# A change to a kernel

A Trainium2 kernel in Tile. Each change is traced through the code before it is run; then its result is given, and at the end why.

## The inputs

From the reference program:

~~~python
D_MODEL = 1024
BATCH = 1
SEQ = 512
DEPTH = 1
PLE_DIM = 256
CHUNK = 128
A_GROUPS = 8
A_GROUP_DIM = D_MODEL // A_GROUPS
A_WIDTH = A_GROUPS * A_GROUP_DIM
B_HEADS = 8
B_QK_DIM = 64
B_V_DIM = 2 * B_QK_DIM
B_QK_WIDTH = B_HEADS * 2 * B_QK_DIM
B_WIDTH = B_HEADS * B_V_DIM
Q_BLOCK = 128
ROPE_THETA = 10000.0
LN_EPS = 1e-5
RMS_EPS = 1e-5
DEEPNORM_ALPHA = (2 * DEPTH) ** 0.25
DEEPNORM_BETA = (8 * DEPTH) ** -0.25
IN_SIZES = (A_WIDTH, A_WIDTH, A_WIDTH, B_QK_WIDTH, B_QK_WIDTH, B_WIDTH, B_WIDTH, D_MODEL, D_MODEL)
IN_WIDTH = sum(IN_SIZES)
IN_OFFSETS = tuple(int(o) for o in np.cumsum(IN_SIZES)[:-1])
B_V_OFFSET = 3 * A_WIDTH + 2 * B_QK_WIDTH
kernel_name = "hybrid_gmlp_diffattn_gated_deepnorm"
_drawn_inputs = setup_inputs
def setup_inputs(seed: int = 0) -> dict:
    key = jax.random.key(seed)
    ks = jax.random.split(key, 24)
    f32 = jnp.float32
    nrm = lambda k, shape, scale: jax.random.normal(k, shape, f32) * scale
    x = nrm(ks[0], (BATCH, SEQ, D_MODEL), 1.0)
    p = nrm(ks[1], (DEPTH, BATCH, SEQ, PLE_DIM), 1.0)
    offset = jax.random.randint(ks[2], (BATCH, 1), 0, 1024, dtype=jnp.int32)
    positions = offset + jnp.arange(SEQ, dtype=jnp.int32)[None, :]
    w_in = nrm(ks[3], (DEPTH, D_MODEL, IN_WIDTH), D_MODEL ** -0.5)
    w_in = w_in.at[:, :, B_V_OFFSET:B_V_OFFSET + B_WIDTH].multiply(DEEPNORM_BETA)
    a_ln_g = 1.0 + nrm(ks[4], (DEPTH, A_WIDTH), 0.05)
    a_ln_b = nrm(ks[5], (DEPTH, A_WIDTH), 0.02)
    a_w_s = nrm(ks[6], (DEPTH, A_GROUPS, CHUNK, CHUNK), CHUNK ** -0.5)
    a_b_s = 1.0 + nrm(ks[7], (DEPTH, A_GROUPS, CHUNK), 0.1)
    b_lam_q1 = nrm(ks[8], (DEPTH, B_QK_DIM), 0.1)
    b_lam_k1 = nrm(ks[9], (DEPTH, B_QK_DIM), 0.1)
    b_lam_q2 = nrm(ks[10], (DEPTH, B_QK_DIM), 0.1)
    b_lam_k2 = nrm(ks[11], (DEPTH, B_QK_DIM), 0.1)
    b_subln_g = 1.0 + nrm(ks[12], (DEPTH, B_V_DIM), 0.05)
    w_branch_a = nrm(ks[13], (DEPTH, A_WIDTH, D_MODEL), A_WIDTH ** -0.5 * DEEPNORM_BETA)
    w_branch_b = nrm(ks[14], (DEPTH, B_WIDTH, D_MODEL), B_WIDTH ** -0.5 * DEEPNORM_BETA)
    w_out = nrm(ks[15], (DEPTH, D_MODEL, D_MODEL), D_MODEL ** -0.5 * DEEPNORM_BETA)
    w_ple = nrm(ks[16], (DEPTH, PLE_DIM, D_MODEL), PLE_DIM ** -0.5 * DEEPNORM_BETA)
    w_ple_gate = nrm(ks[17], (DEPTH, D_MODEL, D_MODEL), D_MODEL ** -0.5)
    ln_g = 1.0 + nrm(ks[18], (DEPTH, D_MODEL), 0.05)
    ln_b = nrm(ks[19], (DEPTH, D_MODEL), 0.02)
    return {"x": x, "p": p, "positions": positions, "w_in": w_in,
            "a_ln_g": a_ln_g, "a_ln_b": a_ln_b, "a_w_s": a_w_s, "a_b_s": a_b_s,
            "b_lam_q1": b_lam_q1, "b_lam_k1": b_lam_k1, "b_lam_q2": b_lam_q2, "b_lam_k2": b_lam_k2,
            "b_subln_g": b_subln_g, "w_branch_a": w_branch_a, "w_branch_b": w_branch_b,
            "w_out": w_out, "w_ple": w_ple, "w_ple_gate": w_ple_gate,
            "ln_g": ln_g, "ln_b": ln_b}
def setup_inputs(seed=0):
    import zlib
    import numpy as np
    out = dict(_drawn_inputs(seed))
    spreads = {}
    factors = {'a_ln_g': 36.242,
     'a_ln_b': 64.0,
     'a_b_s': 8.0,
     'b_lam_q1': 7.441,
     'b_lam_k1': 24.402,
     'b_lam_q2': 38.399,
     'b_lam_k2': 12.436,
     'b_subln_g': 21.502,
     'ln_b': 2.847}
    for name, (base, spread) in spreads.items():
        noise = np.random.default_rng([zlib.crc32(name.encode()), seed]).standard_normal(out[name].shape)
        drawn = base * np.exp(spread * noise) if base else spread * noise
        out[name] = __import__('jax').numpy.asarray(drawn.astype(out[name].dtype))
    for name, factor in factors.items():
        out[name] = (out[name] * factor).astype(out[name].dtype)
    return out
~~~

## The kernel

This version passes the check below. Parts that the changes do not touch are left out, as marked.

~~~python
import heapq
import math
from contextlib import ExitStack
import numpy as np
import concourse.bass as bass
import concourse.tile as tile
from concourse import mybir
from concourse._compat import with_exitstack
from concourse.masks import make_identity
F32 = mybir.dt.float32
F32R = mybir.dt.float32r
BF16 = mybir.dt.bfloat16
I32 = mybir.dt.int32
AF = mybir.ActivationFunctionType
OP = mybir.AluOpType
AX = mybir.AxisListType
P = 128
D = 1024
T = 512
KT = D // P
NT = T // P
NH = 8
DK = 64
HALF = DK // 2
PLE = 256
ALPHA = 2.0 ** 0.25
LAM_INIT = 0.2
EPS = 1e-5
BIG = 1e30
WARM = 9
GATE = 6
ASK = 14
# ... lines 33 to 39 stand in the diff
COMBINE = (10, 10, 13, 11)
TURN = (23, 24, 32, 27)
VALUES = (34, 36, 41, 41)
TAIL = (2, 14, 26, 44)
# ... lines 44 to 62 stand in the diff
RESIDUE = (30, 18)
def two_pi_parts():
    rest, parts = 2.0 * math.pi, []
    for bits in (5, 1, 7, 7):
        e = math.floor(math.log2(rest)) - bits + 1
        q = math.floor(rest / 2.0 ** e) * 2.0 ** e
        parts.append(q)
        rest -= q
    parts.append(float(np.float32(rest)))
    return parts
def feature_units(off, n):
    return [("f", [off + g * P + c for c in range(P)]) for g in range(n)]
# ... lines 75 to 86 stand in the diff
UA, VA, ZA, QO, KO, VO, ZB, GA, GB = (i * D for i in range(9))
QUARTERS = {"11": (0, 1), "21": (2, 3), "12": (4, 5), "22": (6, 7)}
CHAINS = (("a", "11"), ("c", "21"), ("a", "12"), ("b", "22"), ("a", "22"), ("b", "12"), ("a", "21"))
READY = ("11", "21", 0, "22", 1, 2, 3)
MAKING = ((0, "begin", "11"), (2, "begin", "22"), (0, "add", "12"), (2, "add", "12"),
          (1, "begin", 0), (1, "add", "22"), (3, "begin", 1), (3, "add", "21"))
def plan():
    units, steps, made_of = [], [], {}
    def add(name, w, us):
        for u in us:
            steps.append((name, len(units), "", None))
            units.append((w, u))
    def quad(name, w, us):
        first, last = len(units), {}
        units.extend((w, u) for u in us)
        for chain, quarter in CHAINS:
            for j in range(2):
                steps.append((name, first + QUARTERS[quarter][j], chain, last.get((chain, j))))
                last[chain, j] = len(steps) - 1
    def ready_quad(name, w, us):
        first = len(units)
        units.extend((w, u) for u in us)
        for what in READY:
            for j in range(2):
                unit = ("sum", what, j) if isinstance(what, int) else first + QUARTERS[what][j]
                steps.append((name, unit, "xy"[j], None))
        for q, us in QUARTERS.items():
            made_of[q] = [first + u for u in us]
# ... lines 115 to 126 stand in the diff
    quad("gb", "in", token_units(GB))
    quad("pg", "pg", token_units(0))
    add("ple", "ple", [("p", 1), ("p", 0)])
    ready_quad("wb", "b", token_units(0))
    add("wa", "a", token_units(0))
    add("out", "out", token_units(0))
    return units, steps, made_of
UNITS, STEPS, MADE_OF = plan()
FOLLOWS = {step[3]: i for i, step in enumerate(STEPS) if step[3] is not None}
def pack(ws):
    out = np.empty((len(UNITS), P, 1024), np.float32)
    for i, (w, u) in enumerate(UNITS):
        a = ws[w]
        if u[0] == "f":
            cols = u[1]
            if cols[-1] - cols[0] == P - 1:
                s = a[:, cols[0]:cols[0] + P]
            else:
                s = a[:, cols]
            out[i] = s.reshape(KT, P, P).transpose(1, 0, 2).reshape(P, 1024)
# ... lines 147 to 155 left out
def bcast(ap, n, parts=P):
    return bass.AP(tensor=ap.tensor, offset=ap.offset, ap=[[0, parts], [1, n]])
@with_exitstack
def hybrid_layer(ctx: ExitStack, tc: tile.TileContext, a, out: bass.AP):
    nc = tc.nc
    pe, dve, act, pool, sp = nc.tensor, nc.vector, nc.scalar, nc.gpsimd, nc.sync
    ctx.enter_context(tc.manual_schedule())
    consts = ctx.enter_context(tc.tile_pool(name="consts", bufs=1))
    wraw = ctx.enter_context(tc.tile_pool(name="wraw", bufs=3))
    wsp = ctx.enter_context(tc.tile_pool(name="wsp", bufs=4))
    big = ctx.enter_context(tc.tile_pool(name="big", bufs=1))
    psum = ctx.enter_context(tc.tile_pool(name="psum", bufs=1, space=bass.MemoryType.PSUM))
    dram = ctx.enter_context(tc.tile_pool(name="dram", bufs=1, space=bass.MemoryType.DRAM))
    def pbank(tag, bufs):
        return psum.tile([P, T], F32, tag=tag, name=f"ps_{tag}", bufs=bufs)
    def pp():
        return pbank("pp", 3)
    def main_banks():
        return [pp(), pp(), pp(), pbank("tx", 1)]
# ... lines 175 to 178 left out
    def later(n, fn, *args):
        clock[1] += 1
        heapq.heappush(agenda, (clock[0] + n, clock[1], fn, args))
# ... lines 182 to 191 left out
    def three(ps, s_h, s_l, m_h, m_l, first, last, read_within=False):
        product(ps, s_h, m_h, first, False, read_within)
# ... lines 194 to 198 left out
    def cut(h, l, x, alone=False):
        if alone:
            dve.tensor_copy(h, x)
        else:
            act.activation(h, x, AF.Copy)
        dve.tensor_tensor(out=l, in0=x, in1=h.bitcast(F32), op=OP.subtract)
    sums = []
    wsd = dram.tile([4, 2, P, 1024], F32, name="wsd")
    def weights(unit):
        return W[unit] if isinstance(unit, int) else wsd[unit[1], unit[2]]
    def make_sums(at):
        def step(n, what, of, j):
            source = weights(("sum", of, j) if isinstance(of, int) else MADE_OF[of][j])
            if what == "add":
                pool.dma_start(out=wsd[n, j], in_=source, accum_op=OP.add, max_dma_last_dim=4096)
            else:
                sp.dma_start(out=wsd[n, j], in_=source)
        for i, (n, what, of) in enumerate(MAKING):
            for j in range(2):
                later(at[i] + 12 * j, step, n, what, of, j)
    def load(u, pieces=1, first=sp):
# ... lines 220 to 228 left out
        n = 1024 // pieces
        raw[u] = r
        for j in range(pieces):
            queue = sp if j else first
            queue.dma_start(out=r[:, j * n:(j + 1) * n], in_=weights(unit)[:, j * n:(j + 1) * n])
            yield
    def follow(u):
        if u in FOLLOWS:
            raw[FOLLOWS[u]] = raw[u]
            pool.dma_start(out=raw[u], in_=W[STEPS[FOLLOWS[u]][1]], accum_op=OP.add)
# ... lines 239 to 243 left out
    def prep(u, pieces=1):
        if u < len(STEPS) and u not in split:
            run(load(u))
            h, l = parts_of(u)
            n = 1024 // pieces
            for j in range(pieces):
# ... lines 250 to 253 left out
    def spread(u, high=HIGH[0], low=LOW[0]):
# ... lines 255 to 257 left out
        def high_part():
            act.activation(h, raw[u], AF.Copy)
        def low_part():
            dve.tensor_tensor(out=l, in0=raw[u], in1=h.bitcast(F32), op=OP.subtract)
# ... lines 262 to 264 left out
    def next_unit(name):
# ... lines 266 to 273 left out
        return split.pop(u)
    def next_pair(name, i):
# ... lines 276 to 282 left out
        def ask(at, v, fits=lambda chain: True):
            if v < len(STEPS) and fits(STEPS[v][2]):
                later(at, lambda: run(load(v)))
        for v in range(u + 4, u + 8):
            ask(1, v, lambda chain: chain in ("x", "y"))
        within = [bool(v < len(STEPS) and STEPS[v][2]) for v in range(u, u + 6)]
        ask(1 if within[2] else 20, u + 6)
        ask(9, u + 5, lambda chain: chain != "b" and chain != "c")
        ask(12, u + 7, lambda chain: chain != "a" and (chain or within[4]))
        for j, at in enumerate(SPLITS.get(name, SPLITS[""])):
            spread(u + 2 + j, *(BEHIND if i == 5 and j and name != "wb" else at))
        return split.pop(u), split.pop(u + 1)
# ... lines 295 to 297 left out
    def feature_group(ps, name, mh, ml):
        h, l = next_unit(name)
        for k in range(KT):
            s = slice(k * P, (k + 1) * P)
            three(ps, h[:, s], l[:, s], mh[:, k, :], ml[:, k, :], k == 0, k == KT - 1)
    def token_chunk(banks, name, sh, sl):
        for k in range(KT):
# ... lines 305 to 307 left out
            for t in range(NT):
                ts = slice(t * P, (t + 1) * P)
                three(banks[t], sh[:, k, ts], sl[:, k, ts], h[:, m], l[:, m], k == 0, k == KT - 1)
    zeros = big.tile([P, T], BF16, name="zeros", tag="Y")
# ... lines 312 to 315 left out
    xh = big.tile([P, KT, T], F32R, name="xh", tag="X0")
    xl = big.tile([P, KT, T], F32R, name="xl", tag="X1")
    xr = big.tile([P, KT, T], F32, name="xr", tag="U")
    arrive = [load(u, 2, sp if u else act) for u in range(3)]
    next(arrive[0])
    for k in range(KT):
        sp.dma_start(out=xr[:, k, :], in_=a["xT"][k * P:(k + 1) * P, :])
# ... lines 323 to 328 left out
    pool.affine_select(out=mask[:, T - P:], in_=mask[:, T - P:], compare_op=OP.is_ge, fill=-BIG,
                       base=0, pattern=[[-1, P]], channel_multiplier=1)
# ... lines 331 to 338 left out
    lamv = consts.tile([P, 4, DK], F32, name="lamv")
    def load_constants():
        sp.dma_start(out=g08, in_=a["subln_g"].rearrange("a p -> p a"))
        for i, n in enumerate(("q1", "k1", "q2", "k2")):
            sp.dma_start(out=lamv[:, i, :], in_=bcast(a["lam_" + n], DK))
    attn = ExitStack()
    ap_ = attn.enter_context(tc.tile_pool(name="attn", bufs=1))
    v = ap_.tile([P, NT, D], F32, name="v")
    def small(shape, name, bufs=6):
        return consts.tile(shape, F32, name=name, tag=name, bufs=bufs)
    def rope_tables():
        pos = ap_.tile([P, P], I32, name="pos", tag="m", bufs=6)
        ang = ap_.tile([P, P], F32, name="ang", tag="m", bufs=6)
        n = ap_.tile([P, P], F32, name="nn", tag="m", bufs=6)
        made = [ap_.tile([P, P], F32, name="made", tag="m", bufs=6) for _ in range(2)]
        spread_out = dram.tile([2, P, P], F32, name="tables")
        magic = 1.5 * 2.0 ** 23
        near = float(np.float32(2 * math.pi))
        def ask_positions():
            pool.dma_start(out=invf, in_=a["invf"])
            for c in range(NT):
                pool.dma_start(out=pos[c * HALF:(c + 1) * HALF, :],
                             in_=bcast(a["pos"][:, c * P:(c + 1) * P], P, HALF))
# ... lines 362 to 364 left out
        def reduce(parts):
            dve.tensor_scalar(out=n, in0=ang, scalar1=1.0 / (2 * math.pi), scalar2=magic,
                              op0=OP.mult, op1=OP.add)
            dve.tensor_scalar(out=n, in0=n, scalar1=magic, scalar2=None, op0=OP.subtract)
            for c in parts:
                dve.scalar_tensor_tensor(out=ang, in0=n, scalar=-c, in1=ang, op0=OP.mult, op1=OP.add)
        def sines():
            pi32 = float(np.float32(math.pi))
            dve.tensor_scalar(out=ang, in0=ang, scalar1=pi32, scalar2=-pi32, op0=OP.min, op1=OP.max)
            dve.scalar_tensor_tensor(out=n, in0=ang, scalar=-1.0, in1=ang, op0=OP.mult, op1=OP.max)
            act.activation(made[0], ang, AF.Sin)
            act.activation(made[1], n, AF.Sin, bias=halfpi[:, 0:1], scale=-1.0)
        def put():
            for i, t in enumerate(made):
                act.dma_start(out=spread_out[i], in_=t)
# ... lines 380 to 386 stand in the diff
        angles()
        reduce(two_pi_parts())
        yield
        reduce((near, float(np.float32(2 * math.pi - near))))
        sines()
        later(TABLES[0], put)
        later(TABLES[1], get)
        yield
    tables = rope_tables()
    next(tables)
    cuts = [prep(u, 2) for u in range(3)]
    for k in range(KT):
        cut(xh[:, k, :], xl[:, k, :], xr[:, k, :], k == 0)
# ... lines 400 to 406 left out
    def lam_dots():
        junk = small([P, DK], "junk", 1)
        for i in range(2):
            dve.tensor_tensor(out=junk, in0=lamv[:, 2 * i, :], in1=lamv[:, 2 * i + 1, :], op=OP.mult)
            dve.tensor_reduce(out=lamd[:, i:i + 1], in_=junk, axis=AX.X, op=OP.add)
# ... lines 412 to 414 left out
    def lam():
        dve.tensor_tensor(out=neglam, in0=lame[:, 1:2], in1=lame[:, 0:1], op=OP.subtract)
        dve.tensor_scalar(out=neglam, in0=neglam, scalar1=-LAM_INIT, scalar2=None, op0=OP.add)
    tmp = []
    def pairs(turn):
        one, two = [pp(), pp()], [pp(), pbank("tx", 1)]
        return (one, two)[not turn], (one, two)[turn], [pbank("sc", 2) for _ in range(2)]
    def of_parts(h, l, k0, t0):
        def at(t, k):
            ts = slice(t0 + t * P, t0 + (t + 1) * P)
            return h[:, k0 + k, ts], l[:, k0 + k, ts]
        return at
    def of_sum(parts, c):
        def at(t, k):
            ts = slice(t * P, (t + 1) * P)
            return parts[0][:, c, k, ts], parts[1][:, c, k, ts]
        return at
    def operands(h, l, parts):
        s1, s2, n4, s3 = parts if callable(parts[0]) else [of_sum(parts, c) for c in range(4)]
        return (of_parts(h, l, 0, 0), of_parts(h, l, 4, 0), s1, n4, s2, s3, of_parts(h, l, 4, 2 * P))
    def quad(name, left, banks, place, done, last=None):
        X, Y, Z = banks
        kept = {}
        def keep(key, bank):
            kept[key] = tmp[0](key[0])
            act.activation(kept[key], bank, AF.Copy)
        def block(c, t, first, second, op, spare):
            z = place(c, t)
            z = spare if z is None else z
            dve.tensor_tensor(out=z, in0=first, in1=second, op=op)
# ... lines 445 to 447 left out
        def after2(t):
            s1 = kept.pop(("s1", t))
            block(0, t, X[t], s1, OP.add, s1)
# ... lines 451 to 455 left out
        def block_of_6(t):
            s2 = kept.pop(("s2", t))
            block(1, t, Z[t], s2, OP.subtract, s2)
        def after7(t):
            s5 = kept.pop(("s5", t))
            block(1, 2 + t, s5, Y[t], OP.subtract, s5)
        def after4(t):
            z = place(0, 2 + t)
            done(0, 2 + t, tmp[0]("z") if z is None else z, Y[t])
        steps = ((Y, True, after1), (X, True, after2), (Z, True, after5), (Z, False, None),
                 (Y, False, after6), (Y, False, after7), (Y, False, after4))
        for i, (bank, first, after) in enumerate(steps):
            w = next_pair(name, i)
            if i == 6 and last:
                last()
            for t in range(2):
                for k in range(4):
                    h, l = w[k // 2]
                    m = slice((k % 2) * T, (k % 2 + 1) * T)
# ... lines 475 to 481 stand in the diff
        def quarter(k, t):
            return source[:, k:k + 2, t * 2 * P:(t + 1) * 2 * P]
        def piece(kp, j):
            x11, x12 = quarter(2 * kp, 0), quarter(4 + 2 * kp, 0)
            x21, x22 = quarter(2 * kp, 1), quarter(4 + 2 * kp, 1)
            op, x, y = ((OP.subtract, x21, x22), (OP.subtract, made.get(0), x11),
                        (OP.add, made.get(1), x12), (OP.subtract, x11, x21))[j]
            m, h, l = (tile_of(i, j, kp) for i in range(3))
            made[j] = m
            dve.tensor_tensor(out=m, in0=x, in1=y, op=op)
            def store(i, part):
                act.dma_start(out=store_to[i, 2 * j + kp],
                              in_=part.rearrange("p a b -> p (a b)").bitcast(F32))
            def high():
                act.activation(h, m, AF.Copy)
                store(0, h)
            def low():
                dve.tensor_tensor(out=l, in0=m, in1=h.bitcast(F32), op=OP.subtract)
                later(5, store, 1, l)
            later(steps[0], high)
            later(steps[1], low)
# ... lines 503 to 509 stand in the diff
            m.append(ap_.tile([P, T], F32, name="m", tag="m", bufs=6))
            dve.tensor_tensor(out=m[-1], in0=bank, in1=table, op=OP.mult)
        def join():
# ... lines 513 to 547 stand in the diff
                feature_group(bank, name, xh, xl)
            later(at[2 * i], turn, bank, cs)
# ... lines 550 to 556 stand in the diff
        def out_of():
            for i, bank in enumerate(banks):
                act.activation(yb[0][:, 2 * p + i, :], bank, AF.Silu)
        later(at, out_of)
    def attention(p, begin, stretch=1.0):
        todo = {}
        def scores(h, i):
            n = (i + 1) * P
            q, k0, k1 = stacks["q", h], stacks["k", h], stacks["kx", h]
            sc = [pbank("sc", 2) for _ in range(2)]
            for m in range(2):
                for o, kk in enumerate((k0, k1)):
# ... lines 569 to 575 stand in the diff
                                         accum_out=st[:, m:m + 1])
                if m == 0:
                    dve.tensor_scalar(out=st[:, 0:1], in0=st[:, 0:1], scalar1=-math.log(T),
                                      scalar2=None, op0=OP.add)
                act.activation(pr[m][:, :n], pr[m][:, :n], AF.Exp, bias=st[:, m:m + 1], scale=-1.0,
                               accum_out=st[:, 2 + m:3 + m])
            todo[h, i] = pr, st
# ... lines 583 to 596 stand in the diff
        def transposes(h, i):
            n = (i + 1) * P
            ad = todo[h, i]
            tr = pbank("tr", 1)
            for j in range(i + 1):
                pe.transpose(tr[:, j * P:(j + 1) * P], ad[:, j * P:(j + 1) * P], ident)
            at = ap_.tile([P, T], F32, name="at", tag="at", bufs=2)
            act.activation(at[:, :n], tr[:, :n], AF.Copy)
            todo[h, i] = at
        def values(h, i):
            at = todo.pop((h, i))
            if i == 0:
                todo["po", h] = pbank("po", 1)
            po = todo["po", h]
            for j in range(i + 1):
                pe.matmul(po[:, i * P:(i + 1) * P], at[:, j * P:(j + 1) * P],
# ... lines 613 to 619 stand in the diff
            dve.tensor_scalar(out=on, in0=on, scalar1=2.0 ** 64, scalar2=-2.0 ** 64, op0=OP.min, op1=OP.max)
            sq = ap_.tile([P, NT, P], F32, name="sq", tag="at", bufs=2)
            act.activation(sq, on, AF.Square, scale=2.0 ** -8)
            todo["sq", h] = on, sq
        def norm(h):
            on, sq = todo["sq", h]
            ss = small([P, NT], "ss", 2)
            f = small([P, NT], "f", 2)
            ok = small([P, NT], "ok", 2)
            dve.tensor_reduce(out=ss, in_=sq, axis=AX.X, op=OP.add)
            dve.tensor_scalar(out=ok, in0=ss, scalar1=2.0 ** 112, scalar2=None, op0=OP.is_lt)
            dve.tensor_scalar(out=ss, in0=ss, scalar1=2.0 ** 112, scalar2=2.0 ** 16 / P,
                              op0=OP.min, op1=OP.mult)
            dve.tensor_scalar(out=ss, in0=ss, scalar1=EPS, scalar2=None, op0=OP.add)
            pool.tensor_tensor(out=f, in0=ss, in1=mhalf[:, :NT], op=OP.pow)
            pool.tensor_tensor(out=f, in0=f, in1=ok, op=OP.mult)
            todo["f", h] = f
        def scale(h):
            on, _ = todo["sq", h]
            f = todo.pop(("f", h))
            pool.tensor_tensor(out=on, in0=on, in1=f[:, :, None].to_broadcast([P, NT, P]), op=OP.mult)
        def turned(h):
            on, _ = todo.pop(("sq", h))
            tr = pbank("tx" if h < NH - 1 else "tr", 1)
            for i in range(NT):
# ... lines 645 to 647 left out
        at = begin
        for hd in range(2):
            h = 2 * p + hd
            for i in range(NT):
                n = round(at)
# ... lines 653 to 656 left out
                at += PERIOD[i] * stretch
            n += VALUES[NT - 1]
            for d, fn in zip(TAIL, (squares, norm, scale, turned)):
                later(n + d, fn, h)
    later(LAMBDAS[0], load_constants)
    for n, fn in zip(LAMBDAS[1:], (lam_dots, lam_exps, lam)):
        later(n, fn)
    xsy = big.tile([P, 2, 2, 4, 2 * P], F32R, name="xsy", tag="Y")
    pieces = {}
    def sums_of_x(at, steps):
# ... lines 667 to 669 left out
        def place(j, kp, part):
            if j % 2 == 0:
                return xsy[:, j // 2, part, 2 * kp:2 * kp + 2, :]
            i = 4 * (j // 2) + 2 * kp + part
            tag, bufs = (("p0", 3), ("p1", 3), ("at", 2))[i // 3]
            pieces[j, kp, part] = ap_.tile([P, 2, 2 * P], F32R, name="piece", tag=tag, bufs=bufs)
            return pieces[j, kp, part]
        def piece(j, kp):
            if kp == 0 and j < 2:
                raws[j] = ap_.tile([P, 2, 2, 2 * P], F32, name="raw", tag="kq"[j], bufs=3)
            x11, x12 = quarter(2 * kp, 0), quarter(4 + 2 * kp, 0)
            x21, x22 = quarter(2 * kp, 1), quarter(4 + 2 * kp, 1)
            m, other = (raws[i][:, kp] if i in raws else None for i in ((0, 1), (1, 0), (1, 0), (0, 1))[j])
            op, x, y = ((OP.subtract, x21, x22), (OP.subtract, other, x11),
                        (OP.add, m, x12), (OP.subtract, x11, x21))[j]
            dve.tensor_tensor(out=m, in0=x, in1=y, op=op)
            h, l = place(j, kp, 0), place(j, kp, 1)
            def high():
                act.activation(h, m, AF.Copy)
            def low():
# ... lines 690 to 706 stand in the diff
            if j % 2 == 0:
                return tuple(xsy[:, j // 2, part, k, ts] for part in range(2))
            return tuple(pieces[j, k // 2, part][:, k % 2, ts] for part in range(2))
        return at
    sums[:] = [lambda: ap_.tile([P, 1024], F32, name="wa", tag="kx", bufs=3)]
    sums_of_x(SUMS_OF_X, (4, 9))
    first_kq = main_banks()
    for k in range(KT):
        if k % 2 == 0:
            h, l = next_unit("kq")
# ... lines 717 to 725 stand in the diff
            run(load(u + j))
    yb = []
    def place_yb():
        yb.append(big.tile([P, NH, T], F32, name="yb", tag="Y"))
    def place_v(c, t):
        return v[:, t, c * T:(c + 1) * T]
    def v_done(c, t, z, source):
# ... lines 733 to 750 stand in the diff
        rope("k", p)
# ... lines 752 to 779 stand in the diff
    post = ctx.enter_context(tc.tile_pool(name="post", bufs=1))
    sums[:] = [lambda: post.tile([P, 1024], F32, name="wa", tag="wa", bufs=3)]
    tmp[0] = lambda name: post.tile([P, T], F32, name=name, tag="t", bufs=6)
    def sum_tiles():
        return [post.tile([P, 4, 4, 2 * P], F32R, name=n, tag=tag) for n, tag in (("xsh", "P0"), ("xsl", "P1"))]
    xs = sum_tiles()
    of_x = operands(xh, xl, xs)
    load_first_sums("va")
    def load_sum(parts, source, c):
# ... lines 789 to 796 stand in the diff
    aux = post.tile([P, 2, 8, P], F32, name="aux", tag="R")
    wsT, bst = aux[:, 0], aux[:, 1]
    def mask_ws():
        pool.affine_select(out=wsT, in_=wsT, compare_op=OP.is_ge, fill=0.0, base=0,
                           pattern=[[0, 8], [1, P]], channel_multiplier=-1)
    later(190, sp.dma_start, wsT, a["wsT"])
    later(215, sp.dma_start, ga_t, bcast(a["a_ln_g"], D))
    later(240, sp.dma_start, ba_t, bcast(a["a_ln_b"], D))
    later(265, sp.dma_start, bst.rearrange("p g t -> p (g t)"), bcast(a["a_b_s"], D))
    later(290, mask_ws)
    za_groups(range(HELD, KT), lambda: tmp[0]("sz"))
    def rstd_of(st):
        mv = small([P, 2], "mv")
        dve.bn_aggr(out=mv, in_=st)
        dve.tensor_scalar(out=mv[:, 1:2], in0=mv[:, 1:2], scalar1=EPS, scalar2=None, op0=OP.add)
        rs = small([P, 1], "rs")
        pool.tensor_tensor(out=rs, in0=mv[:, 1:2], in1=mhalf[:, 0:1], op=OP.pow)
        return mv, rs
    def va_done(c, t, z, source):
        act.activation(z, source, AF.Gelu)
    def va_norm(t):
        st = small([P, 2, 6], "vst", 4)
        z = va[:, t, :]
        for c in range(2):
            dve.bn_stats(out=st[:, c, :], in_=va[:, t, c * T:(c + 1) * T])
        mv, rs = rstd_of(st)
        def centre():
            dve.scalar_tensor_tensor(out=z, in0=z, scalar=mv[:, 0:1], in1=ga_t,
                                     op0=OP.subtract, op1=OP.mult)
        def shift():
            dve.scalar_tensor_tensor(out=z, in0=z, scalar=rs[:, 0:1], in1=ba_t,
                                     op0=OP.mult, op1=OP.add)
        later(8, centre)
        later(16, shift)
    def spatial(g):
        sa = pbank("tr" if g % 2 else "po", 1)
        for t in range(NT):
            pe.matmul(sa[:, t * P:(t + 1) * P], va[:, t, g * P:(g + 1) * P], wsT[:, g, :],
                      start=True, stop=True)
        def gated():
            y = ua[:, g, :]
            y2 = tmp[0]("y")
            dve.tensor_tensor(out=y2.rearrange("p (n t) -> p n t", n=NT),
                              in0=sa.rearrange("p (n t) -> p n t", n=NT),
                              in1=bst[:, None, g, :].to_broadcast([P, NT, P]), op=OP.add)
# ... lines 842 to 844 left out
    for t in range(NT):
        later(NORM[t], va_norm, t)
    for g in range(KT):
        later(SPATIAL[0] + SPATIAL[1] * g, spatial, g)
    gates = {n: dram.tile([NT, 2, P, T], F32, name=f"gate_{n}") for n in ("ga", "gb")}
    def gate_done(name):
        def done(c, t, z, source):
            act.activation(z, source, AF.Sigmoid)
            sp.dma_start(out=gates[name][t, c], in_=z)
        return done
    quad("ga", of_x, pairs(False), lambda c, t: None, gate_done("ga"))
    quad("gb", of_x, pairs(True), lambda c, t: None, gate_done("gb"))
    phl = []
    def load_p():
        phl.append(post.tile([P, 2, 2, T], F32R, name="phl", tag="R"))
        for k in range(2):
            pt = tmp[0]("pt")
            sp.dma_start(out=pt, in_=a["pT"][k * P:(k + 1) * P, :])
            later(40 + 12 * k, cut, phl[0][:, 0, k, :], phl[0][:, 1, k, :], pt)
    later(64, load_p)
    base = post.tile([P, NT, D], F32, name="base", tag="V")
    def embedding_gate(c, t, z, source):
        act.activation(z, source, AF.Sigmoid)
    quad("pg", of_x, pairs(False), lambda c, t: base[:, t, c * T:(c + 1) * T], embedding_gate)
    gate = {}
    def load_gate(name, c, t):
        gate[name, c, t] = tmp[0]("gate")
        sp.dma_start(out=gate[name, c, t], in_=gates[name][t, c])
    def embed(c, t, bank):
        z = base[:, t, c * T:(c + 1) * T]
        dve.tensor_tensor(out=z, in0=bank, in1=z, op=OP.mult)
    def residue(c, t):
        z = base[:, t, c * T:(c + 1) * T]
        x = tmp[0]("x")
        sp.dma_start(out=x, in_=a["x"][t * P:(t + 1) * P, c * T:(c + 1) * T])
        later(20, lambda: dve.scalar_tensor_tensor(out=z, in0=x, scalar=ALPHA, in1=z,
                                                   op0=OP.mult, op1=OP.add))
    ybh = big.tile([P, KT, T], F32R, name="ybh", tag="X0")
    ybl = big.tile([P, KT, T], F32R, name="ybl", tag="X1")
# ... lines 884 to 888 left out
    banks = other_banks(), [tx, pp(), pp(), pp()]
    for i, (g, half) in enumerate([(g, 0) for g in range(KT)] + [(g, 1) for g in range(4, KT)]):
        later(CUT_YB[0] + CUT_YB[1] * i, cut_yb, g, half)
    for i, c in enumerate((0, 2, 1, 3)):
        later(4 + 22 * i, load_sum, ys, ysd, c)
    for c in (1, 0):
        h, l = next_unit("ple")
        for t in range(NT):
            ts = slice(t * P, (t + 1) * P)
            for k in range(2):
                m = slice(k * T, (k + 1) * T)
                three(banks[c][t], phl[0][:, 0, k, ts], phl[0][:, 1, k, ts], h[:, m], l[:, m], k == 0, k == 1)
            later(1, embed, c, t, banks[c][t])
    ya = []
    def cut_ya(g):
        cut(ya[0][:, g, :], ya[1][:, g, :], ua[:, g, :])
    def begin_ya():
        ya.extend(post.tile([P, KT, T], F32R, name=n, tag=tag) for n, tag in (("yah", "P0"), ("yal", "P1")))
        for g in range(KT):
            later(CUT_YA[0] + CUT_YA[1] * g, cut_ya, g)
    mb = []
    def place_b(c, t):
        if not mb:
            mb.append(big.tile([P, NT, D], F32, name="mb", tag="Y"))
        return mb[0][:, t, c * T:(c + 1) * T]
    def mb_done(c, t, z, source):
        dve.tensor_tensor(out=z, in0=source, in1=gate.pop(("gb", c, t)), op=OP.mult)
    def load_gates_b(c, t, tag):
        two = post.tile([P, 2, T], F32, name="two", tag=tag)
        gate["gb", c, t], gate["gb", c, t + 1] = two[:, 0, :], two[:, 1, :]
        sp.dma_start(out=two, in_=gates["gb"][t:t + 2, c].rearrange("t p n -> p t n"))
    for i, (c, t) in enumerate(((0, 0), (1, 0), (1, 2), (0, 2))):
        later(GATES_B[i], load_gates_b, c, t, "gb"[i % 2])
# ... lines 922 to 924 left out
    lg = post.tile([P, D], F32, name="lg", tag="g")
# ... lines 926 to 935 left out
    def merge_turn(c, t, m):
        bank = pp() if c else pbank("sc", 2)
        for j in range(4):
            pe.transpose(bank[:, j * P:(j + 1) * P], m[:, j * P:(j + 1) * P], ident)
        at = slice(4 * c, 4 * c + 4), slice(t * P, (t + 1) * P)
# ... lines 941 to 944 left out
    for c in range(2):
        banks = main_banks() if c else other_banks()
# ... lines 947 to 966 left out
    banks = other_banks()
# ... lines 968 to 971 left out
    for t in range(NT):
        ts = slice(t * P, (t + 1) * P)
        n = T if t < NT - 1 else T // 2
        for j in range(T // n):
            bank = pp()
# ... lines 977 to 1022 left out
~~~

## The check

Each version is built for the chip and then run in the instruction-level simulator with its race detector on. The run must end, and the outputs must be finite and agree with the reference within bounds. A version can fail by a data race, a semaphore race, a deadlock, NaN or inf, wrong values, a read of memory that it has not written, or a refusal by the build. The simulator fills memory that was never written with NaN and refuses most reads of bytes that still belong to an earlier tile. Tile gives a tile its slot at its first write; tiles of one tag take their slots in the order in which the code first writes them, while other ready work may be reordered; a deadlock over slots is found when the kernel is built.

## Change 1, to the kernel above

~~~diff
--- before.py
+++ after.py
@@ -33,7 +33,8 @@
 EARLY_ASK = ("k", "q", "zb")
 HIGH = (2,)
 LOW = (12,)
-ROPE = (2, 6, 8, 14, 18, 24)
+ROPE = (2, 6, 8, 14, 18)
+STACK = (14, 4)
 BEGIN = 14
 STRETCH = 1.0
 PERIOD = (13, 16, 20, 23)
@@ -44,19 +45,20 @@
 NORM = (4, 50, 148, 172)
 SPLITS = {"wb": ((4, 7), (13, 16)), "": ((1, 4), (8, 12))}
 BEHIND = (8, 14)
+GELU = 22
+SILU = (20,)
 SPATIAL = (222, 22)
 MAKE = (2, 26, 146, 170, 290, 314, 440, 490)
 TABLES = (30, 44)
-TURN_K = (8, 11, 14, 17, 20, 26, 30, 66)
-TURN_Q = (36, 40, 44, 48, 54, 118, 122, 142)
-LAMBDAS = (110, 240, 268, 330)
-FIRST_GATE = 120
-SWAP = 116
-SUMS_OF_X = (60, 66, 76, 82, 126, 132, 190, 200)
-STORES = ((130, 6), (142, 6), (200, 6), (250, 6))
+TURN_K = (8, 11, 14, 17, 20, 26, 30)
+TURN_Q = (36, 40, 44, 48, 54, 60, 64)
+LAMBDAS = (130, 280, 316, 376)
+FIRST_GATE = 168
+SUMS_OF_X = (60, 66, 76, 82, 112, 118, 98, 104)
 SUMS_OF_Y = (90, 120, 150, 180, 250, 268, 286, 304)
-XS = (4, 26)
-HELD = 2
+XS = (2, 8, 30, 13)
+EARLY = 1
+HELD = 3
 CUT_YB = (2, 6)
 CUT_YA = (4, 6)
 GATES_B = (14, 40, 62, 126)
@@ -75,12 +77,8 @@
 def rope_units(off, pair):
     out = []
     for a in range(2):
-        cols = []
-        for hd in range(2):
-            for m in range(2):
-                base = off + (2 * pair + hd) * P + m * DK + a * HALF
-                cols += list(range(base, base + HALF))
-        out.append(("f", cols))
+        first = off + 2 * pair * P + a * HALF
+        out.append(("f", [first + u * DK + r for r in range(HALF) for u in range(4)]))
     return out
 def token_units(off):
     return [("t", off + c * T, kk) for c in range(2) for kk in range(4)]
@@ -115,12 +113,13 @@
     cols = [c for _, u in rope_units(KO, 0) + rope_units(QO, 0) for c in u]
     add("kq", "in", [("c", cols, kk) for kk in range(4)])
     add("zb", "in", feature_units(ZB, 2))
+    add("ua", "in", feature_units(UA, EARLY))
     quad("v", "in", token_units(VO))
     for p in range(1, 4):
         add("k", "in", rope_units(KO, p))
         add("q", "in", rope_units(QO, p))
         add("zb", "in", feature_units(ZB + 2 * p * P, 2))
-    add("ua", "in", feature_units(UA, KT))
+    add("ua", "in", feature_units(UA + EARLY * P, KT - EARLY))
     add("za", "in", feature_units(ZA, 8))
     quad("va", "in", token_units(VA))
     quad("ga", "in", token_units(GA))
@@ -380,7 +379,7 @@
         def get():
             for i, (queue, t) in enumerate(((sp, sn), (pool, cs))):
                 for u in range(4):
-                    queue.dma_start(out=t[u * HALF:(u + 1) * HALF, :].rearrange("f (c j) -> f c j", c=NT),
+                    queue.dma_start(out=t[u:P:4, :].rearrange("f (c j) -> f c j", c=NT),
                                    in_=spread_out[i].rearrange("(c f) j -> f c j", c=NT))
         ask_positions()
         yield
@@ -475,7 +474,6 @@
                     three(bank[t], *left[i](t, k), h[:, m], l[:, m], first and k == 0, k == 3, True)
                 if after:
                     later(1, after, t)
-    xsd = dram.tile([2, 8, P, T], F32, name="xsd")
     ysd = dram.tile([2, 8, P, T], F32, name="ysd")
     def sums_of(source, store_to, tile_of, at, steps):
         made = {}
@@ -503,7 +501,7 @@
         for i, n in enumerate(at):
             later(n, piece, i // 4, i % 4)
     stacks = {}
-    def rope(name, p, banks=None, at=None, swaps=10):
+    def rope(name, p, banks=None, at=None, stack=STACK):
         A, B = banks or (pp(), pp())
         m, parts = [], []
         def turn(bank, table):
@@ -513,35 +511,26 @@
             pool.tensor_tensor(out=m[0], in0=m[0], in1=m[3], op=OP.subtract)
             pool.tensor_tensor(out=m[2], in0=m[2], in1=m[1], op=OP.add)
         def high():
+            parts.append(ap_.tile([P, 4, T], F32R, name="hl", tag="hl"))
             for j in range(2):
-                h = ap_.tile([P, T], F32R, name=f"h{j}", tag=f"h{j}")
-                act.activation(h, m[2 * j], AF.Copy)
-                parts.append(h)
+                act.activation(parts[0][:, j, :], m[2 * j], AF.Copy)
         def low():
+            hl = parts[0]
             for j in range(2):
-                l = ap_.tile([P, T], F32R, name=f"l{j}", tag=f"l{j}")
-                pool.tensor_tensor(out=l, in0=m[2 * j], in1=parts[j].bitcast(F32), op=OP.subtract)
-                parts.append(l)
-        def stack(swaps):
+                pool.tensor_tensor(out=hl[:, 3 - j, :], in0=m[2 * j], in1=hl[:, j, :].bitcast(F32),
+                                   op=OP.subtract)
             for hd in range(2):
-                s = ap_.tile([P, 2, T], F32R, name=name, tag=name, bufs=3)
-                stacks[name, 2 * p + hd] = s
-                for b, src in enumerate((parts[0], parts[1], parts[2], parts[3])):
-                    for i in range(2):
-                        u = 2 * hd + i
-                        queue = pool if name == "q" and p == 0 and i else sp
-                        queue.dma_start(out=s[b * HALF:(b + 1) * HALF, i, :].bitcast(F32),
-                                           in_=src[u * HALF:(u + 1) * HALF, :].bitcast(F32))
-            if name == "k":
-                for hd in range(2):
-                    later(swaps + 10 * hd, swap, 2 * p + hd)
-        def swap(h):
-            s = ap_.tile([P, 2, T], F32R, name="kx", tag="kx", bufs=3)
-            stacks["kx", h] = s
-            k = stacks["k", h]
-            for b in range(2):
-                sp.dma_start(out=s[b * DK:(b + 1) * DK, :, :].bitcast(F32),
-                             in_=k[(1 - b) * DK:(2 - b) * DK, :, :].bitcast(F32))
+                later(stack[0] + stack[1] * hd, get, hd)
+        def get(hd):
+            h = 2 * p + hd
+            for n in ("k", "kx") if name == "k" else ("q",):
+                s = ap_.tile([P, 2, T], F32R, name=n, tag=n, bufs=3)
+                stacks[n, h] = s
+                for i in range(2):
+                    rows = parts[0][2 * hd + i:P:4]
+                    if n == "kx":
+                        rows = rows[:, ::-1]
+                    sp.dma_start(out=s[:, i, :].bitcast(F32), in_=rows.bitcast(F32))
         at = at or ROPE[:2] + ROPE
         for i, bank in enumerate((A, B)):
             if not banks:
@@ -550,7 +539,6 @@
             later(at[2 * i + 1], turn, bank, sn)
         for n, fn in zip(at[4:], (join, high, low)):
             later(n, fn)
-        later(at[7], stack, swaps)
     def gate_b(p, banks, at):
         for bank in banks:
             feature_group(bank, "zb", xh, xl)
@@ -569,7 +557,9 @@
                     pe.matmul(sc[m][:, :n], q[:, m, i * P:(i + 1) * P], kk[:, m, :n],
                               start=o == 0, stop=o == 1)
             pr = [ap_.tile([P, T], F32, name=f"p{m}", tag=f"p{m}", bufs=3) for m in range(2)]
-            st = small([P, 4], "st")
+            if i == 0:
+                todo["st", h] = small([P, NT, 4], "sth", 2)
+            st = todo["st", h][:, i, :]
             for m in range(2):
                 dve.tensor_tensor_reduce(out=pr[m][:, :n], in0=sc[m][:, :n], in1=mask[:, T - n:],
                                          scale=-(DK ** -0.5), scalar=3e38, op0=OP.add, op1=OP.min,
@@ -583,14 +573,11 @@
         def combine(h, i):
             n = (i + 1) * P
             pr, st = todo[h, i]
-            if i == 0:
-                todo["r0", h] = small([P, NT], "r0h", 2)
             r1 = small([P, 1], "r1")
             dve.reciprocal(out=r1, in_=st[:, 3:4])
             rho = small([P, 1], "rho")
             dve.tensor_scalar(out=rho, in0=r1, scalar1=st[:, 2:3], scalar2=neglam[:, 0:1],
                               op0=OP.mult, op1=OP.mult)
-            dve.reciprocal(out=todo["r0", h][:, i:i + 1], in_=st[:, 2:3])
             dve.scalar_tensor_tensor(out=pr[0][:, :n], in0=pr[1][:, :n], scalar=rho[:, 0:1],
                                      in1=pr[0][:, :n], op0=OP.mult, op1=OP.add)
             todo[h, i] = pr[0]
@@ -613,7 +600,8 @@
                           v[:, j, h * P:(h + 1) * P], start=j == 0, stop=j == i)
         def squares(h):
             po = todo.pop(("po", h))
-            r0 = todo.pop(("r0", h))
+            r0 = small([P, NT], "r0h", 2)
+            dve.reciprocal(out=r0, in_=todo.pop(("st", h))[:, :, 2])
             on = ap_.tile([P, NT, P], F32, name="on", tag="on")
             dve.tensor_tensor(out=on, in0=po.rearrange("p (i d) -> p i d", i=NT),
                               in1=r0[:, :, None].to_broadcast([P, NT, P]), op=OP.mult)
@@ -690,17 +678,8 @@
                 dve.tensor_tensor(out=l, in0=m, in1=h.bitcast(F32), op=OP.subtract)
             later(steps[0], high)
             later(steps[1], low)
-        def store(j, part):
-            act.dma_start(out=xsd[part, 2 * j:2 * j + 2].rearrange("e p t -> p e t"),
-                         in_=xsy[:, j // 2, part].rearrange("p (e a) t -> p e (a t)", e=2).bitcast(F32))
-        def store_piece(j, kp, part):
-            act.dma_start(out=xsd[part, 2 * j + kp],
-                         in_=pieces[j, kp, part].rearrange("p a b -> p (a b)").bitcast(F32))
         for i, n in enumerate(at):
             later(n, piece, i // 2, i % 2)
-        for j, (n, apart) in enumerate(STORES):
-            for i in range(2 if j % 2 == 0 else 4):
-                later(n + apart * i, *((store, j, i) if j % 2 == 0 else (store_piece, j, i // 2, i % 2)))
     def of_piece(j):
         def at(t, k):
             ts = slice(t * P, (t + 1) * P)
@@ -717,9 +696,18 @@
         for i, bank in enumerate(first_kq):
             s = slice((k % 2) * T + i * P, (k % 2) * T + (i + 1) * P)
             three(bank, h[:, s], l[:, s], xh[:, k, :], xl[:, k, :], k == 0, k == KT - 1)
-    rope("k", 0, first_kq[:2], TURN_K, SWAP)
+    rope("k", 0, first_kq[:2], TURN_K)
     rope("q", 0, first_kq[2:], TURN_Q)
     gate_b(0, (pbank("tr", 1), pbank("po", 1)), FIRST_GATE)
+    ua = big.tile([P, KT, T], F32, name="ua", tag="U")
+    def ua_out(g, bank):
+        act.activation(ua[:, g, :], bank, AF.Copy)
+    def ua_groups(groups):
+        for g in groups:
+            bank = pp()
+            feature_group(bank, "ua", xh, xl)
+            later(2, ua_out, g, bank)
+    ua_groups(range(EARLY))
     def load_first_sums(name):
         u = min(u for u in range(len(STEPS)) if STEPS[u][0] == name)
         for j in range(2):
@@ -733,18 +721,10 @@
         if source is not z:
             act.activation(z, source, AF.Copy)
     tmp.append(lambda name: ap_.tile([P, T], F32, name=name, tag="m", bufs=6))
-    later(FIRST_GATE - 1, place_yb)
+    later(FIRST_GATE - 24 * EARLY - 1, place_yb)
     quad("v", operands(xh, xl, [of_piece(j) for j in range(4)]),
          ([pp(), pp()], [pbank("sc", 2) for _ in range(2)], [pp(), pbank("tx", 1)]), place_v, v_done)
     sums.clear()
-    ua = big.tile([P, KT, T], F32, name="ua", tag="U")
-    def ua_out(g, bank):
-        act.activation(ua[:, g, :], bank, AF.Copy)
-    def ua_groups(groups):
-        for g in groups:
-            bank = pp()
-            feature_group(bank, "ua", xh, xl)
-            later(2, ua_out, g, bank)
     make_sums(MAKE)
     for p in range(1, 4):
         attention(p - 1, BEGIN)
@@ -752,28 +732,38 @@
         rope("q", p)
         gate_b(p, (pp(), pp()), GATE)
     attention(3, BEGIN, STRETCH)
+    parts_of_y = []
     def of_rope(i, j, kp):
         if kp:
             return post.tile([P, 2, 2 * P], F32R if i else F32, name=f"s{i}", tag="t", bufs=6)
-        tag, bufs = (("m", 6), (f"h{j % 2}", 1), (f"l{j % 2}", 1))[i]
-        return ap_.tile([P, 2, 2 * P], F32R if i else F32, name="s" + tag, tag=tag, bufs=bufs)
+        if i == 0:
+            return ap_.tile([P, 2, 2 * P], F32, name="sm", tag="m", bufs=6)
+        if not parts_of_y:
+            parts_of_y.append(ap_.tile([P, 4, 2, 2 * P], F32R, name="hl", tag="hl"))
+        return parts_of_y[0][:, j % 2 * 2 + i - 1]
     sums_of(yb[0], ysd, of_rope, SUMS_OF_Y, (10, 18))
-    ua_groups(range(KT))
+    ua_groups(range(EARLY, KT))
     def ua_gelu(g):
         act.activation(ua[:, g, :], ua[:, g, :], AF.Gelu)
     def za_groups(groups, tile_of):
         def gate_a(g, bank):
             sz = tile_of()
-            act.activation(sz, bank, AF.Silu)
+            def silu(source):
+                act.activation(sz, source, AF.Silu)
+                later(4, times)
             def times():
                 dve.tensor_tensor(out=ua[:, g, :], in0=ua[:, g, :], in1=sz, op=OP.mult)
-            later(4, times)
+            if g < len(SILU):
+                act.activation(sz, bank, AF.Copy)
+                later(SILU[g], silu, sz)
+            else:
+                silu(bank)
         for g in groups:
             bank = pp()
             feature_group(bank, "za", xh, xl)
             later(2, gate_a, g, bank)
     for g in range(KT):
-        later(4 + 2 * g, ua_gelu, g)
+        later(GELU + 2 * g, ua_gelu, g)
     za_groups(range(HELD), lambda: ap_.tile([P, T], F32, name="sz", tag="m", bufs=6))
     flush(8)
     attn.close()
@@ -789,8 +779,30 @@
         for i, part in enumerate(parts):
             sp.dma_start(out=part[:, c].rearrange("p (e a) t -> p e (a t)", e=2).bitcast(F32),
                          in_=source[i, 2 * c:2 * c + 2].rearrange("e p t -> p e t"))
-    for i, c in enumerate((0, 2, 1, 3)):
-        later(XS[0] + XS[1] * i, load_sum, xs, xsd, c)
+    def sums_again(at, steps):
+        x = {}
+        def ask(kp):
+            if kp:
+                two = post.tile([P, 2, 2, T], F32, name="xt", tag="R")
+                x[kp] = two[:, 0], two[:, 1]
+            else:
+                x[kp] = [post.tile([P, 2, T], F32, name="xt", tag=tag) for tag in "gb"]
+            for i in range(2):
+                k = 4 * i + 2 * kp
+                sp.dma_start(out=x[kp][i], in_=a["xT"][k * P:(k + 2) * P, :].rearrange("(k p) t -> p k t", p=P))
+        def piece(kp, j):
+            x11, x12, x21, x22 = (x[kp][i][:, :, t * 2 * P:(t + 1) * 2 * P] for t in range(2) for i in range(2))
+            c, m, op, first, second = ((0, x22, OP.subtract, x21, x22), (3, x21, OP.subtract, x11, x21),
+                                       (1, x11, OP.subtract, x22, x11), (2, x12, OP.add, x11, x12))[j]
+            h, l = (part[:, c, 2 * kp:2 * kp + 2, :] for part in xs)
+            dve.tensor_tensor(out=m, in0=first, in1=second, op=op)
+            later(steps[0], lambda: act.activation(h, m, AF.Copy))
+            later(steps[1], lambda: dve.tensor_tensor(out=l, in0=m, in1=h.bitcast(F32), op=OP.subtract))
+        for kp in range(2):
+            later(at[0] + at[1] * kp, ask, kp)
+            for j in range(4):
+                later(at[2] + at[3] * (4 * kp + j), piece, kp, j)
+    sums_again(XS, (5, 10))
     va = post.tile([P, NT, D], F32, name="va", tag="V")
     ga_t = post.tile([P, D], F32, name="ga_t", tag="g")
     ba_t = post.tile([P, D], F32, name="ba_t", tag="b")
~~~

### Trace

1. The hunks in order.
- Constants: `ROPE` shortens, `STACK` is new, `SWAP` and `STORES` go; `TURN_K`, `TURN_Q`, `SUMS_OF_X`, `FIRST_GATE`, `XS`, `HELD` and `LAMBDAS` move.
- `rope_units`: column order. `plan`: one `ua` unit goes before `v`.
- `get` of the tables: rows `t[u:P:4]`.
- `xsd` goes, with its stores.
- `rope`: one `hl` tile replaces h0, h1, l0, l1; `k`, `kx` and `q` are filled by DMA from it.
- Attention: `sth` tile per head.
- `ua` (tag `U`) made early; `place_yb` time; `of_rope` uses `hl`.
- `za` split; `sums_again` uses tags `g`, `b`, `R`.

2. Is the new row order consistent? `first + u * DK + r for r in range(HALF) for u in range(4)` puts unit u, frequency r on row 4r+u. Row 0 is (0,0), row 65 is (r=16,u=1), row 127 is (31,3). The table write `t[u:P:4, :]` puts frequency f on row 4f+u, the same map. `cols[-1]-cols[0]` is 3*64+31 = 223, not 127, so `pack` takes the gather branch. Consistent.

3. Do the stacks give the right product? `hl[:, j]` holds h0, h1 and `hl[:, 3 - j, :]` puts l0 in block 3, l1 in block 2. A q or k stack has, on row 4r+b, block b of (h0,h1,l1,l0). `kx` reads `rows[:, ::-1]`, that is (l0,l1,h1,h0). k with q gives h0h0+h1h1+l1l1+l0l0; kx with q gives the four cross terms. The values are right. The source has dim 0 of 32 rows stepping 4 partitions and later dims inside the row, which the SBUF page of the Trainium skill allows. The source is [32,4,512] and the destination `s[:, i, :]` is [128,512], equal in elements; whether the builder accepts unlike shapes is not shown, a small open risk.

4. Clock unit. `FIRST_GATE - 24 * EARLY - 1` matches 24 ticks per feature group: 8 values of k times three products. With the kq start as 0, kq takes 8*4*3 = 96 ticks, `gate_b(0)` runs 96 to 144, the early `ua` 144 to 168, and `v` has seven steps of 2*4*3 = 24 ticks, 168 to 336. `out_of` falls at 144+168 = 312 and `place_yb` at 168+143 = 311, so `yb[0]` exists. Tag `Y`: `xsy` serves s1 and n4, steps 2 and 3, ended by 264. That closes.

5. `SUMS_OF_X` runs j=3 at 98 and 104, before j=2 at 112 and 118. j=3 writes `raws[0]`, last read by j=1 at 76 and 82; j=2 updates `raws[1]` after j=1's cuts at 91. Fine. If `source` there is `xr` (its lines are left out), it is last read by 118, and `ua` on tag `U` is first written at 170. Fine.

6. `hl`, one slot: k's `high` at 96+26 = 122, `low` at 126, `get` at 140 and 144. q's `high` is at 156, after those reads are issued. The tile is 4*512*4 = 8192 bytes, equal to the four old tiles. Closes as long as k's `get` DMAs can complete.

7. Can they? `get` allocates `s = ap_.tile([P, 2, T], F32R, name=n, tag=n, bufs=3)`, with n = "kx". The tag is shared: `sums[:] = [lambda: ap_.tile([P, 1024], F32, name="wa", tag="kx", bufs=3)]`, in force until `sums.clear()` after the `v` quad. Before the change `kx` was written by `swap` at `TURN_K[7] + SWAP` = 66+116 = 182 ticks past 96, so at 278 and 288. Now the two `kx` tiles are first written at 140 and 144, before `v` starts at 168.

8. How long do the `wa` tiles live? `CHAINS` for a quad has "a" at steps 0, 2, 4 and 6, each with j = 0 and 1, and `follow` keeps the tile: `raw[FOLLOWS[u]] = raw[u]`, then an accumulating DMA into it. So two "a" tiles live from before step 0 to the cut of step 6. The old last cut: step 5 began at 144+120 = 264, and `BEHIND` (8,14) puts its low part at 278, exactly when the old first `kx` was written. The old `SWAP` fits a wait for the chain. The choice between `wraw` and `sums` inside `load` is left out; `load_first_sums`, which loads the first two steps of a quad (both "a"), points to chain "a" using `sums`.

9. Who frees the `kx` stacks? `kx` of heads 0 and 1 is read only by `scores`, in `attention(0, BEGIN)`, issued after the quad for `v`. So both stay allocated through all of `v`, leaving one of three slots for `wa`.

10. Both write orders are tried.
- If `kx` 0 and 1 precede the `wa` tiles: slots are kx0, kx1, wa j=0. The load of wa j=1 on `sp` waits for a slot. wa j=0 is released only after step 6's cut; kx only after attention. Step 0 needs wa j=1 for k = 2 and 3 (`w[k // 2]`), so the PE cannot pass step 0.
- If both `wa` tiles are loaded first: slots are wa0, wa1, kx0. kx1's DMA at 144 on `sp` waits for wa0 or wa1, released after step 6. Under `tc.manual_schedule()` `sp` issues its instructions in the order written, and the later unit loads in `queue = sp if j else first` (default `first=sp`) stand behind it. Step 3 of `v` needs units from such loads, so step 6 is not reached.
Either order closes a cycle. If chain "b" used the tag instead, its pair j=0,1 also lives from step 3 to step 5 and needs two slots; the same cycle. Only chain "c", with no follow, would fit in one slot.

11. Remaining places. `sth`: column 2 is written by the Exp accumulator for every i before `squares` reads `[:, :, 2]`. `of_rope` reuses `hl` blocks for j and j+2, in program order. `sums_again`: pieces at 30 to 121, last cut at 131; `aux` on `R` is written at 190 and `ga_t` at 215. j=0 gives x21-x22, j=1 x11-x21, j=2 (x21-x22)-x11, j=3 that plus x12: the old sums on the same c. Slot sizes match (4 KiB and 8 KiB). `silu` in place is followed by `times` 4 later. All close.

12. Weighing. Values and lifetimes elsewhere hold. The one structural fault is the loss of the delay for `kx`: two long-lived stacks enter a three-slot tag that a two-tile chain still needs through `v`. It holds on every schedule if, as the names indicate, chain "a" draws from `sums`. The open points are the hidden lines of `load` and the unlike DMA shapes. The forecast is a slot deadlock found at the build.

Verdict before the run: it deadlocks (chance of passing: 23 in 100).

### Result

The version deadlocked.

~~~text
DeadlockException: Deadlock detected!
Tile kx_470 (needed by I-471, InstDMACopy from kernel.py::533) is waiting for a slot of tag 'kx' (without tag= or offset=, a tile's tag is its name) of pool 'attn' (bufs=3); all of that tag's slots are held by kx_458, wa_275, wa_311.
Tile hl_492 (needed by I-493, InstActivation from kernel.py::516) is waiting for a slot of tag 'hl' (without tag= or offset=, a tile's tag is its name) of pool 'attn' (bufs=1); all of that tag's slots are held by hl_416.
If the tiles on a line above must be live at the same time, raise bufs= for their tag or give some of them another tag.
  line 1031, in kernel: with tile.TileContext(nc) as tc:
~~~

## Trying a fix

Steps 7 to 10 found this fault, the second order of step 10: kx_470 waits because kx_458, wa_275 and wa_311 hold tag `kx`; hl_492 waits behind hl_416, which kx_470 still must read. Pair 0 needs a late `kx`, copied from its `k` stack so `hl` goes free.

~~~diff
--- before.py
+++ after.py
@@ -36,4 +36,5 @@
 ROPE = (2, 6, 8, 14, 18)
 STACK = (14, 4)
+SWAP = 164
 BEGIN = 14
 STRETCH = 1.0
@@ -524,5 +525,5 @@
         def get(hd):
             h = 2 * p + hd
-            for n in ("k", "kx") if name == "k" else ("q",):
+            for n in ("k", "kx") if name == "k" and p else (name,):
                 s = ap_.tile([P, 2, T], F32R, name=n, tag=n, bufs=3)
                 stacks[n, h] = s
@@ -532,4 +533,12 @@
                         rows = rows[:, ::-1]
                     sp.dma_start(out=s[:, i, :].bitcast(F32), in_=rows.bitcast(F32))
+            if name == "k" and not p:
+                later(SWAP + 6 * hd, swap, h)
+        def swap(h):
+            s = ap_.tile([P, 2, T], F32R, name="kx", tag="kx", bufs=3)
+            stacks["kx", h] = s
+            k = stacks["k", h]
+            for b in range(4):
+                sp.dma_start(out=s[b:P:4].bitcast(F32), in_=k[3 - b:P:4].bitcast(F32))
         at = at or ROPE[:2] + ROPE
         for i, bank in enumerate((A, B)):
~~~

The two first `kx` tiles are now written at 304 and 314, after the last cut of chain "a" at 302 and before the first scores at 350. Row 4r+b takes row 4r+3-b of `k`, the same order as `rows[:, ::-1]`, and `hl` is free before q's `high` at 156. Open risks are the partition-strided copies inside SBUF and a fault hidden later, in the `za` or `sums_again` part. Both look smaller than the fault removed. Chance of passing: 82 in 100.

The patched version read memory that it had not written, or went out of bounds.

~~~text
RuntimeError: Attempt to read data for sbuf tensor neglam_192 (id: 34) accessed memory that's uninitialized
~~~

### A second try, on top of the first

The run shows that the deadlock is gone: the build ended and the simulator now reports an unwritten read of `neglam_192`, a fault that it hid. Only `lam` writes `neglam`, and `LAMBDAS` ends in 376, likely counted from tick 0. Only `combine` reads it. With the early `ua` group, `v` ends at 336; `BEGIN` puts the first `scores` at 350, and `COMBINE[0]`, likely counted from there, puts the first `combine` at 360. So the read comes before the write in program order, and no dependency can hold it back. Before the change the pair was 330 and 336. The change moved attention by 24 ticks and `lam` by 46. A repair has to run `lam` before 360; moving attention would disturb more. `lam_exps` at 316 can stay.

~~~diff
--- before.py
+++ after.py
@@ -54,5 +54,5 @@
 TURN_K = (8, 11, 14, 17, 20, 26, 30)
 TURN_Q = (36, 40, 44, 48, 54, 60, 64)
-LAMBDAS = (130, 280, 316, 376)
+LAMBDAS = (130, 280, 316, 354)
 FIRST_GATE = 168
 SUMS_OF_X = (60, 66, 76, 82, 112, 118, 98, 104)
~~~

354 is the old 330 plus the 24 ticks of the early group, so `lam` keeps its lead of 6 over the first `combine` at 360, as in the passing kernel. It still follows `lam_exps` at 316, and Tile makes it wait for their result. No tile or byte is added. What is left is a further fault in the later parts, such as `sums_again` or the split `za` groups, whose ticks recount as sound. Chance of passing: 83 in 100.

The patched version passed the check.

The run confirms that with `lam` at 354 the unwritten read of `neglam` is gone and the outputs agree. Both patches cure the faults for the check; the patched version was not run on a chip. "Only `combine` reads it" is false: `lam` also has `in0=neglam`. The tick origin, the reading of `COMBINE[0]` and the statement that only `lam` writes `neglam` rested on left-out lines. Given up is pair 0's direct `kx` fill from `hl`.

## Why change 1 failed

The first rule is the one the message states: a tile waits at its first write until its tag has a free slot, and with three slots in `kx` the borrowers in `name="wa", tag="kx", bufs=3` count as well. Before the change the delay of `swap` kept pair 0's stacks out of the tag until the `wa` pair's last cut.

The second rule concerns values: Tile makes a read wait for a write only if that write comes before it in program order, so a read placed first is not held back and can find memory that's uninitialized, as the message puts it. What protected `neglam` before was only the choice of `LAMBDAS`, which put `lam` 6 ticks ahead of the first `combine`.

On a chip. The build stops while the instructions are being ordered, so no program exists and nothing reaches a chip.

The trace in hindsight. The forecast was right, by the real cause. Steps 7 to 10 decided it, and the second case of step 10, "wa0, wa1, kx0", is the printed holder list. One citation in step 3 fails: the SBUF page's dim-0 rule is for the compute engines and asks for a step of exactly one row, so it is no ground for accepting a DMA source that steps four partitions; it refers to the DMA page for the DMA form. Step 6 closed only on condition that k's `get` DMAs complete; they do not, and the trace did not follow the second wait, for `hl`. Step 8 rested on the left-out lines of `load`; the `wa` holders settle that chain tiles sit in tag `kx`. Step 3's doubt over unlike DMA shapes is settled for the build and simulator: the patched version keeps that line for `k`, `q` and the later pairs' `kx`. Step 12's "Values and lifetimes elsewhere hold" is false: the first try's run showed an unwritten read of `neglam`. Step 1 listed `LAMBDAS` among the moved constants, and step 4 had the ticks for `v`, but no step compared `lam` at 376 with the first `combine`.

To carry over. When a change moves the first write of a long-lived tile earlier, list every other tile of its tag, including lambdas that borrow the tag, and count the slots live from the new write until the borrowers' last use. When it moves scheduled ticks, compare each write with the first read of its result, whichever of the two moved.
